# A change to a kernel

A Trainium2 kernel in Tile for eight cores. Each change is traced through the code before it is run; then its result is given, and at the end why.

## The inputs

From the reference program:

~~~python
D_MODEL = 1024
BATCH = 1
SEQ = 1024
DEPTH = 1
HEAD_DIM = 64
DILATIONS = (1, 4, 16)
KEYS_PER_QUERY = 128
WINDOWS = tuple(KEYS_PER_QUERY * d for d in DILATIONS)
N_GROUPS = len(DILATIONS)
HEADS_PER_GROUP = 4
ATT_HEADS = N_GROUPS * HEADS_PER_GROUP
ATT_WIDTH = ATT_HEADS * HEAD_DIM
ATT_OUT_WIDTH = HEADS_PER_GROUP * HEAD_DIM
QUERY_BLOCK = 64
N_BUCKETS = 32
MAX_DISTANCE = WINDOWS[-1]
RWKV_HEADS = D_MODEL // HEAD_DIM
RWKV_WIDTH = RWKV_HEADS * HEAD_DIM
DECAY_LORA = 64
ICLR_LORA = 64
GATE_LORA = 128
RWKV_COLS = 3 * RWKV_WIDTH + DECAY_LORA + ICLR_LORA + GATE_LORA
N_BRANCHES = 2
IN_COLS = 3 * ATT_WIDTH + RWKV_COLS + N_BRANCHES * D_MODEL
D_FF = 4 * D_MODEL
NORM_EPS = 1e-6
LN_X_EPS = 64e-5
L2_EPS = 1e-12
kernel_name = "hybrid_dilated_attn_rwkv7_gated_block"
_drawn_inputs = setup_float32
def setup_float32(seed: int = 0) -> dict:
    key = jax.random.key(0)
    ks = jax.random.split(key, 32)
    L = DEPTH
    nrm = lambda k, shape, scale: jax.random.normal(k, shape, jnp.float32) * scale
    gain = lambda k, shape: 1.0 + 0.05 * jax.random.normal(k, shape, jnp.float32)
    return {
        "x": nrm(ks[0], (BATCH, SEQ, D_MODEL), 1.0),
        "rel_bias": nrm(ks[1], (N_BUCKETS, ATT_HEADS), 0.2),
        "norm_mix_pre": gain(ks[2], (L, D_MODEL)),
        "norm_mix_post": gain(ks[3], (L, D_MODEL)),
        "norm_ffn_pre": gain(ks[4], (L, D_MODEL)),
        "norm_ffn_post": gain(ks[5], (L, D_MODEL)),
        "w_in": nrm(ks[6], (L, D_MODEL, IN_COLS), D_MODEL ** -0.5),
        "b_gate": nrm(ks[7], (L, N_BRANCHES * D_MODEL), 0.02),
        "shift_mu": jax.random.uniform(ks[8], (L, RWKV_COLS), jnp.float32),
        "w0": jax.random.uniform(ks[9], (L, RWKV_WIDTH), jnp.float32, -6.0, 1.0),
        "w_w2": nrm(ks[10], (L, DECAY_LORA, RWKV_WIDTH), 0.1 * DECAY_LORA ** -0.5),
        "a0": nrm(ks[11], (L, RWKV_WIDTH), 0.1),
        "w_a2": nrm(ks[12], (L, ICLR_LORA, RWKV_WIDTH), 0.5 * ICLR_LORA ** -0.5),
        "w_g2": nrm(ks[13], (L, GATE_LORA, RWKV_WIDTH), GATE_LORA ** -0.5),
        "k_k": 0.85 + 0.05 * jax.random.normal(ks[14], (L, RWKV_WIDTH), jnp.float32),
        "k_a": gain(ks[15], (L, RWKV_WIDTH)),
        "r_k": nrm(ks[16], (L, RWKV_HEADS, HEAD_DIM), 0.1),
        "ln_x_w": gain(ks[17], (L, RWKV_WIDTH)),
        "ln_x_b": nrm(ks[18], (L, RWKV_WIDTH), 0.02),
        "w_att_branch": nrm(ks[19], (L, ATT_OUT_WIDTH, D_MODEL), ATT_OUT_WIDTH ** -0.5),
        "w_rwkv_branch": nrm(ks[20], (L, RWKV_WIDTH, D_MODEL), RWKV_WIDTH ** -0.5),
        "w_out": nrm(ks[21], (L, D_MODEL, D_MODEL), D_MODEL ** -0.5),
        "w_ffn1": nrm(ks[22], (L, D_MODEL, D_FF), D_MODEL ** -0.5),
        "w_ffn2": nrm(ks[23], (L, D_FF, D_MODEL), D_FF ** -0.5),
    }
def setup_float32(seed=0):
    import zlib
    import numpy as np
    out = dict(_drawn_inputs(seed))
    spreads = {}
    factors = {'b_gate': 8.0, 'w_w2': 8.0, 'ln_x_b': 4.038}
    for name, (base, spread) in spreads.items():
        noise = np.random.default_rng([zlib.crc32(name.encode()), seed]).standard_normal(out[name].shape)
        drawn = base * np.exp(spread * noise) if base else spread * noise
        out[name] = __import__('jax').numpy.asarray(drawn.astype(out[name].dtype))
    for name, factor in factors.items():
        out[name] = (out[name] * factor).astype(out[name].dtype)
    return out
def setup_inputs():
    return {k: jnp.asarray(v).astype(jnp.bfloat16) for k, v in setup_float32(0).items()}
~~~

## The kernel

This version passes the check below. Parts that the changes do not touch are left out, as marked.

~~~python
import math
import ml_dtypes
import numpy as np
import concourse.bass as bass
from concourse import mybir
BF = mybir.dt.bfloat16
F32 = mybir.dt.float32
ACTF = mybir.ActivationFunctionType
ALU = mybir.AluOpType
AX = mybir.AxisListType
GROUPS = [list(range(8))]
C8 = ("core_a", "core_b", "hbm")
NEG = -1.0e30
DILS = (1, 4, 16)
STARTS = [0, 1, 2, 3, 4, 5, 6, 7, 8, 9, 10, 11, 12, 13, 14, 15, 16, 22, 30, 40, 54, 73, 99,
          134, 182, 246, 332, 450, 609, 825, 1117, 1513]
LVEC = (1280, 384, 384)
def input_shard_spec():
    return {
        "w0": (None, C8),
        "a0": (None, C8),
        "w_w2": (None, None, C8),
# ... lines 23 to 35 left out
    def lvl(b):
        return (((r // (2 * b)) == (c // (2 * b))) & ((r // b) % 2 == 0) & ((c // b) % 2 == 1)).astype(np.float32)
    def lvl_t(b):
        return (((r // (2 * b)) == (c // (2 * b))) & ((r // b) % 2 == 1) & ((c // b) % 2 == 0)).astype(np.float32)
    same = (i[:, None] // 64) == (i[None, :] // 64)
# ... lines 41 to 74 left out
def kernel(tc, ins, outs):
    nc = tc.nc
    pe, act, dve, pool, sp = nc.tensor, nc.scalar, nc.vector, nc.gpsimd, nc.sync
    PS = bass.MemoryType.PSUM
# ... lines 79 to 83 left out
    bias_dram = nc.dram_tensor("bias_vecs", [1, sum(LVEC)], BF)
    from contextlib import ExitStack
    with ExitStack() as ctx:
        cp = ctx.enter_context(tc.tile_pool(name="const", bufs=1))
        wp = ctx.enter_context(tc.tile_pool(name="wbig", bufs=4, side="right"))
        psa = ctx.enter_context(tc.tile_pool(name="psa", bufs=2, space=PS))
        psb = ctx.enter_context(tc.tile_pool(name="psb", bufs=3, space=PS))
        psc = ctx.enter_context(tc.tile_pool(name="psc", bufs=1, space=PS))
        def A():
            return psa.tile([128, 1024], F32, name="pa", tag="pa")
        def B(dt=F32):
            return psb.tile([128, 512] if dt is F32 else [128, 1024], dt, name="pb", tag="pb")
        p2 = ctx.enter_context(ExitStack())
        pp = p2.enter_context(tc.tile_pool(name="rw", bufs=1))
        p1 = ctx.enter_context(ExitStack())
        rp = p1.enter_context(tc.tile_pool(name="prep", bufs=1, side="right"))
        xp = p2.enter_context(tc.tile_pool(name="proj", bufs=1))
        p0 = ExitStack()
        x0 = p0.enter_context(tc.tile_pool(name="xload", bufs=1))
        def coll(*pairs):
            outs_ = [p[0] for p in pairs]
            with tc.collective(replica_groups=GROUPS, shared_outs=outs_, sems=1) as cc:
                (rsem,) = cc.sems
                inc = 0
                for o, i, kw in pairs:
                    inc += cc.remote_dma_broadcast_einops(o, i, remote_sem=rsem, **kw)
                cc.wait_inc(rsem, inc, acquire=outs_)
        warm = cp.tile([128, 128], BF, name="warm")
        pool.memset(warm[:], 0.0)
        mhalf = cp.tile([128, 16], F32, name="mhalf")
        pool.memset(mhalf[:], -0.5)
        pw = cp.tile([128, 1], F32, name="pw")
        pool.memset(pw[:], 1.0)
        pool.tensor_tensor(pw[:], pw[:], mhalf[:, 0:1], ALU.pow)
        wps = psb.tile([128, 512], F32, name="pb", tag="pb")
        for _ in range(40):
            pe.matmul(wps[:, 0:128], warm[:], warm[:], start=True, stop=True)
        lnb10 = cp.tile([128, 1], F32, name="lnb10")
        pool.memset(lnb10[:], 10.0 * math.log(2.0))
        rstm = rp.tile([128, 512], BF, name="rstm")
        pool.memset(rstm[:], 1.0)
        pool.memset(rstm[:].rearrange("p (c t) -> p c t", t=64)[:, :, 0:1], 0.0)
        EL = rp.tile([128, 16, 66], BF, name="EL")
        pool.memset(EL[:, :, 0:1], 1.0)
        NCC = 4 * 128 + 11 * 64 + 8
        cst = cp.tile([128, NCC], BF, name="cst")
        sp.dma_start(out=cst[:, 0:128], in_=c_const[:, 0:128])
        prow1 = cp.tile([8, 128], BF, name="prow1")
        pool.dma_start(out=prow1[:], in_=ins["norm_mix_pre"][0, :].rearrange("(a b) -> a b", a=8))
        xt = [x0.tile([128, 1024], BF, name=f"x{n}") for n in range(8)]
# ... lines 134 to 137 left out
        GC = R0 + 3328
        prow = cp.tile([28, 128], BF, name="prow")
# ... lines 140 to 150 left out
        wl = xp.tile([128, 8, 256], BF, name="wl")
        sp.dma_start(out=wl[:], in_=w_in[0, :, R0 + 3072:R0 + 3328].rearrange("(k p) c -> p k c", p=128))
        sp.dma_start(out=cst[:, 128:], in_=c_const[:, 128:])
        wr = xp.tile([128, 3, 8, 128], BF, name="wr")
        for j in (1, 0, 2):
            sp.dma_start(out=wr[:, j], in_=w_in[0, :, bass.ds(pid * 128 + R0 + j * 1024, 128)].rearrange("(k p) c -> p k c", p=128))
        relb = cp.tile([33, 3], BF, name="relb")
# ... lines 158 to 160 left out
        oh = [x0.tile([33, 1024], BF, name="oh0", tag="oh", bufs=1), x0.tile([33, 1024], BF, name="oh1", tag="oh1", bufs=1)]
# ... lines 162 to 165 left out
        def K(i):
            return cst[:, 512 + i * 64:512 + (i + 1) * 64]
# ... lines 168 to 172 left out
        wlo2 = cp.tile([128, 128], BF, name="wlo2")
        sp.dma_start(out=wlo2[0:64, :], in_=ins["w_w2"][0, :, :])
        sp.dma_start(out=wlo2[64:128, :], in_=ins["w_a2"][0, :, :])
        wg2 = cp.tile([128, 128], BF, name="wg2")
        sp.dma_start(out=wg2[:], in_=ins["w_g2"][0, :, :])
        wg = xp.tile([128, 8, 256], BF, name="wg")
        sp.dma_start(out=wg[:], in_=w_in[0, :, bass.ds(pid * 256 + GC, 256)].rearrange("(k p) c -> p k c", p=128))
        AORD = [(0, 0), (0, 1), (0, 2), (1, 1), (1, 2), (1, 0), (2, 1), (2, 2), (2, 0)]
        wa = xp.tile([128, 8, 576], BF, name="wa")
# ... lines 182 to 184 left out
        lnwb = cp.tile([128, 2, 128], BF, name="lnwb")
# ... lines 186 to 188 left out
        def wtile(pl, src, kk):
            t = pl.tile([128, kk, 4096 // kk], BF, name="wb", tag="wb")
            sp.dma_start(out=t[:], in_=src.rearrange("(k p) c -> p k c", p=128))
            return t
# ... lines 193 to 197 left out
        def wload(pl, n):
            for _ in range(n):
                wts.append(wtile(pl, *wsrc[len(wts)]))
        ssq = cp.tile([128, 9], F32, name="ssq")
        rst = cp.tile([128, 9], F32, name="rst")
        def rsq(dst, src, n, eps):
            pool.tensor_scalar(dst, src, 1.0 / 1024, eps, ALU.mult, ALU.add)
            pool.tensor_tensor(dst, dst, mhalf[:, 0:n], ALU.pow)
        hT = xp.tile([128, 8, 1024], BF, name="hT")
        diag = x0.tile([128, 8, 128], BF, name="diag")
        lnw_ = cp.tile([128, 1], F32, name="lnwarm")
# ... lines 209 to 211 left out
        gmix = cp.tile([128, 8], F32, name="gmix")
        dve.tensor_copy(gmix[:], pt1[:, 0:8])
        for _ in range(44):
# ... lines 215 to 225 left out
        def evac_scaled(i, out, in_, scale_ap):
            if i % 2 == 0:
                act.activation(out, in_, ACTF.Copy, scale=scale_ap)
            else:
                dve.tensor_scalar(out, in_, scale_ap, None, ALU.mult)
# ... lines 231 to 240 left out
        par_t = cp.tile([128, 28], F32, name="par_t")
        dve.tensor_copy(par_t[:], pt[:, 0:28])
        omu = cp.tile([128, 5], F32, name="omu")
        dve.tensor_scalar(omu[:], par_t[:, 0:5], -1.0, 1.0, ALU.mult, ALU.add)
        hb = cp.tile([128, 2], F32, name="hb")
        dve.tensor_scalar(hb[:], par_t[:, 5:7], 0.5, None, ALU.mult)
        hbg = cp.tile([128, 2], F32, name="hbg")
        dve.tensor_scalar(hbg[:], par_t[:, 26:28], 0.5, None, ALU.mult)
        kac = cp.tile([128, 2], F32, name="kac")
# ... lines 250 to 252 left out
        hrk = cp.tile([128, 2], BF, name="hrk")
        dve.tensor_scalar(hrk[:], hind, par_t[:, 9:10], None, ALU.mult)
        HT = [slice(0, 512), slice(512, 1024)]
        def shift(src, mi, out, hf):
            o = out if out.shape[1] == 512 else out[:, HT[hf]]
            f1 = rp.tile([128, 512], BF, name="f1", tag="f1", bufs=3)
            act.activation(f1[:], src[hf], ACTF.Copy, scale=omu[:, mi:mi + 1])
            dve.scalar_tensor_tensor(o[:, 1:512], src[hf][:, 0:511], par_t[:, mi:mi + 1], f1[:, 1:512], ALU.mult, ALU.add)
            if hf == 0:
                pool.tensor_copy(o[:, 0:1], f1[:, 0:1])
            else:
                dve.scalar_tensor_tensor(o[:, 0:1], src[0][:, 511:512], par_t[:, mi:mi + 1], f1[:, 0:1], ALU.mult, ALU.add)
        def proj(w):
            ts = [A()[:, 0:512], B()[:]]
            for nf in range(2):
                for k in range(8):
                    pe.matmul(ts[nf], w[:, k], hT[:, k, HT[nf]], start=(k == 0), stop=(k == 7))
            return ts
        def T2(name):
            return rp.tile([128, 1024], BF, name=name)
        def tmp(name, dt=BF):
            return rp.tile([128, 512] if dt is BF else [128, 1024], dt, name=name, tag="tmp" if dt is BF else "tmpf", bufs=11 if dt is BF else 3)
        kx, vx = T2("kx"), T2("vx")
        hs = range(2)
        AR = pp.tile([128, 8, 2, 128], BF, name="AR")
        EmL, ta, btl, ktl, rk, sg = T2("EmL"), T2("ta"), T2("btl"), T2("ktl"), T2("rk"), T2("sg")
        eLC = pp.tile([128, 16], F32, name="eLC")
# ... lines 280 to 290 left out
        for hf in hs:
            ss = psc.tile([128, 512], F32, name="pc", tag="pc")
# ... lines 293 to 301 left out
        for i, parts in enumerate((((0, 0, 512), (0, 512, 512)), ((0, 0, 256), (1, 256, 256), (1, 512, 128), (2, 640, 384)))):
            bvec = x0.tile([1, 1024], BF, name="bvec", tag="bvec", bufs=2)
            for nf in range(2):
                ps = psc.tile([128, 512], F32, name="pc", tag="pc")
# ... lines 306 to 328 left out
        for hf in hs:
# ... lines 330 to 339 left out
            def ar(i):
                return AR[:, bs, i, :].rearrange("p b (c t) -> p b c t", t=64)
            def b3(ap):
                return ap.rearrange("p (b c t) -> p b c t", c=2, t=64)
            def el(off):
                return EL[:].rearrange("p (b c) t -> p b c t", c=2)[:, bs, :, off:off + 64]
# ... lines 346 to 354 left out
        v1 = rp.tile([128, 1024], BF, name="v1")
# ... lines 356 to 358 left out
        lsend = rp.tile([128, 128], BF, name="lsend")
        p0.close()
        p3 = p2.enter_context(tc.tile_pool(name="units", bufs=1))
        bt12 = {}
        def bt0_load(r, a):
            t = pp.tile([128, 640], BF, name="bt0", tag="bt0", bufs=4)
            n0 = 512 + 128 * a
            sp.dma_start(out=t[:, 0:n0], in_=bass.AP(bias_dram, 131 - 128 * a - 2 * r, [[4, 128], [1, n0]]))
            return t
        for a in range(2):
            n1 = 128 + 128 * a
            t = pp.tile([128, 2, n1], BF, name=f"bt12_{a}")
# ... lines 371 to 375 left out
        def hown(k):
            return hT[:, k, :].rearrange("p (i r q) -> p r i q", r=2, q=2)[:, :, :, bass.ds(par, 1)]
        def attn_proj(c0, m, scale, name):
            ps = A()
            for k in range(8):
                pe.matmul(ps[0:m, 0:512].rearrange("p (r i) -> p r i", r=2), wa[:, k, c0:c0 + m], hown(k)[:, :, :, 0], start=(k == 0), stop=(k == 7))
            ts = []
            for i, sc in enumerate(scale):
                t = pp.tile([64, 512], BF, name=f"{name}{i}")
                act.activation(t[:], ps[64 * i:64 * i + 64, 0:512], ACTF.Copy, scale=sc)
                ts.append(t)
            return ts
        q0, q1 = attn_proj(0, 128, (0.125, 0.125), "t1")
        q2, k1 = attn_proj(128, 128, (0.125, 1.0), "t2")
        def U(name):
            return p3.tile([128, 16, 64], BF, name=name, tag="u", bufs=14)
        def K4(name, shape, dt=BF):
            return p3.tile(shape, dt, name=name, tag="k4", bufs=4)
        H = [slice(0, 64), slice(64, 128)]
        def m2(mask2, n):
            return mask2.rearrange("p (a c) -> p a c", a=1).broadcast_to([128, n, mask2.shape[1]])
        def uv(t, h):
            return t[:].rearrange("p (b h) c -> p b h c", h=2)[:, :, h, :]
        def v3(ap, n):
            return ap.rearrange("p (b c) -> p b c", b=n)
        btl_b = lambda b: btl[:, b * 128:(b + 1) * 128]
        ktl_b = lambda b: ktl[:, b * 128:(b + 1) * 128]
        QB = [range(0, 4), range(4, 8)]
        QS = [slice(0, 4), slice(4, 8)]
        QU = [slice(0, 8), slice(8, 16)]
        Nm, T_, TT_, RB = U("Nm"), U("T_"), U("TT_"), U("RB")
        Bt = K4("Bt", [128, 16, 128])
        KR = K4("KR", [128, 16, 2, 64])
        vt, be, ke = U("vt"), U("be"), U("ke")
        flq = lambda tl, q: tl[:, QU[q], :].rearrange("p b c -> p (b c)")
        for q in range(2):
# ... lines 412 to 418 left out
            psn = [B(), psc.tile([128, 512], F32, name="pc", tag="pc")]
# ... lines 420 to 430 left out
        def premask(lv):
            t = U("NL")
            for q in range(2):
                (dve if lv == 2 else pool).tensor_tensor(t[:, QU[q]], Nm[:, QU[q]], m2(m_lvl[lv], 8), ALU.mult)
            return t
# ... lines 436 to 440 left out
        lrec = rp.tile([128, 8, 128], BF, name="lrec")
        AG = dict(repeat="R p f -> S p R f")
        coll((lrec[:], lsend[:], AG))
        lr1 = [lrec[:, 0:4].rearrange("p r f -> p (r f)"), lrec[:, 4:8].rearrange("p r f -> p (r f)")]
        v12 = pp.tile([128, 4, 128], BF, name="v12")
        v0 = pp.tile([128, 8, 64], BF, name="v0")
        k0 = pp.tile([64, 1024], BF, name="k0")
        k2_ = pp.tile([64, 512], BF, name="k2_")
# ... lines 449 to 469 left out
        oT = pp.tile([64, 8, 2, 32], BF, name="oT")
        def att_tile(r, a):
# ... lines 472 to 493 left out
            mx = pp.tile([128, 4], F32, name="mx", tag="mx", bufs=2)
            P = pp.tile([128, 1152], BF, name="P", tag="P", bufs=1)
            sm = pp.tile([128, 4], F32, name="sm", tag="sm", bufs=2)
            if a == 0:
                dve.reduce_max(mx[:, 2:3], sA[:, 0:nk], AX.X, negate=True)
                act.activation(P[:, 0:nk], sA[:, 0:nk], ACTF.Exp, bias=mx[:, 2:3], accum_out=sm[:, 2:3])
            else:
                dve.reduce_max(mx[:, 0:1], sA[:, 0:wA], AX.X)
                dve.reduce_max(mx[:, 1:2], sb, AX.X)
                dve.reduce_max(mx[:, 2:3], mx[:, 0:2], AX.X, negate=True)
                act.activation(P[:, 0:wA], sA[:, 0:wA], ACTF.Exp, bias=mx[:, 2:3], accum_out=sm[:, 0:1])
                act.activation(P[:, wA:nk], sb, ACTF.Exp, bias=mx[:, 2:3], accum_out=sm[:, 1:2])
            yield
            if a == 1:
# ... lines 508 to 511 left out
            PT = pp.tile([128, 9, 128], BF, name="PT", tag="PT", bufs=1)
            pt_ = psa.tile([128, 2048], BF, name="pt", tag="pa")
            for j in range(nb):
                pe.transpose(pt_[:, j * 128:(j + 1) * 128], P[:, j * 128:(j + 1) * 128], ident)
            yield
            m = min(nb, 8)
            act.activation(PT[:, 0:m, :].rearrange("p a b -> p (a b)"), pt_[:, 0:m * 128], ACTF.Copy)
            if nb > 8:
                dve.tensor_copy(PT[:, 8, :], pt_[:, 1024:1152])
            yield
            po = sA
            for j in range(nb):
                if j < n0 // 128:
                    vb = v0[:, 3 * a + j, :]
                elif j < wA // 128:
                    vb = v12[:, r * 2 + j - n0 // 128, 64:128]
                else:
                    vb = v12[:, r * 2 + j - wA // 128, 0:64]
                pe.matmul(po[0:64, 0:128], vb, PT[:, j, :], start=(j == 0), stop=(j == nb - 1))
            dve.tensor_copy(oT[:, 4 * a:4 * a + 4, r, :], po[0:64, 0:128].rearrange("p (s i) -> p s i", s=4))
            yield
        gsend = pp.tile([128, 8, 2, 128], BF, name="gsend")
        def gate(j):
            ps = A()
            for nf in range(2):
                for k in range(8):
                    pe.matmul(ps[:, HT[nf]], wg[:, k, j * 128:(j + 1) * 128], hT[:, k, HT[nf]], start=(k == 0), stop=(k == 7))
                    if k == 7:
                        act.activation(gsend[:, nf * 4:nf * 4 + 4, j, :], ps[:, HT[nf]].rearrange("p (s f) -> p s f", s=4), ACTF.Tanh, scale=0.5, bias=hbg[:, j:j + 1])
                    yield
        for hf in hs:
            lo = 1 - hf
            pool.tensor_tensor(v1[:, hf * 512 + lo:hf * 512 + 512], v1[:, hf * 512 + lo:hf * 512 + 512], vraw[:, hf * 512 + lo - 1:hf * 512 + 511], ALU.add)
        def side_work(q):
            psn = [B(), B()]
            for b in QB[q]:
                for h in range(2):
                    for c in range(2):
                        pe.matmul(psn[h][H[c], (b % 4) * 128:(b % 4 + 1) * 128], ktl_b(b)[H[h], H[c]], AR[H[h], b, :, H[c]], start=True, stop=True, skip_group_check=True)
            for h in range(2):
                act.activation(KR[:].rearrange("p (b h) a c -> p b h (a c)", h=2)[:, QS[q], h, :], v3(psn[h][:], 4), ACTF.Copy)
            pool.tensor_tensor(KR[:, QU[q], 0, :], KR[:, QU[q], 0, :], m2(m_upneg, 8), ALU.mult)
            pool.tensor_tensor(KR[:, QU[q], 1, :], KR[:, QU[q], 1, :], m2(m_upinc, 8), ALU.mult)
            pool.tensor_tensor(RB[:, QU[q]], RB[:, QU[q]], m2(m_upinc, 8), ALU.mult)
            yield
            for src, dst in ((lambda b: vx[:, b * 128:(b + 1) * 128], vt), (lambda b: AR[:, b, 0, :], None), (btl_b, be), (ktl_b, ke)):
                ps = B(BF)
                for j, b in enumerate(QB[q]):
                    pe.transpose(ps[:, j * 128:(j + 1) * 128], src(b), ident)
                if dst is None:
                    act.activation(Bt[:, QU[q], 0:64], ps[:, 0:512].rearrange("p (u i) -> p u i", i=64), ACTF.Copy, scale=-1.0)
                else:
                    act.activation(flq(dst, q), ps[:, 0:512], ACTF.Copy)
                yield
            ps = B()
            for j in range(8):
                u = q * 8 + j
                for c in range(2):
                    pe.matmul(ps[H[c], j * 64:(j + 1) * 64], KR[H[c], u, 0, :], vt[H[c], u, :], start=True, stop=True, skip_group_check=True)
            act.activation(Bt[:, QU[q], 64:128], v3(ps[:], 8), ACTF.Copy)
            yield
        def both(*gens):
            gens = list(gens)
            while gens:
                for g in list(gens):
                    try:
                        next(g)
                        yield
                    except StopIteration:
                        gens.remove(g)
        def serial(*gens):
            for g in gens:
                yield from g
        def fill(g, n=1):
            for _ in range(n):
                next(g, None)
        back = both(serial(side_work(0), side_work(1)), serial(vproj(), att_tile(0, 0), att_tile(1, 0), att_tile(0, 1), att_tile(1, 1)))
        gates = serial(gate(0), gate(1))
        for lv in (2, 4, 8, 16, 32):
            NL = NLn
            NLn = premask(2 * lv) if lv < 32 else None
            G = U("G")
            Tn = U("Tn") if lv < 32 else None
            TTn = U("TTn")
            for q in range(2):
                ps = B()
                for j in range(8):
                    u = q * 8 + j
                    for c in range(2):
                        pe.matmul(ps[H[c], j * 64:(j + 1) * 64], NL[H[c], u, :], TT_[H[c], u, :], start=True, stop=True, skip_group_check=True)
                act.activation(flq(G, q), ps[:], ACTF.Copy)
            fill(back, 2)
            for q in range(2):
                ps = B()
                for j in range(8):
                    u = q * 8 + j
                    for c in range(2):
                        pe.matmul(ps[H[c], j * 64:(j + 1) * 64], T_[H[c], u, :], G[H[c], u, :], start=True, stop=True, skip_group_check=True)
                dve.tensor_tensor(flq(TTn, q), ps[:], flq(TT_, q), ALU.add)
                if Tn is not None:
                    ps = B()
                    if q == 1:
                        pe.matmul(ps[:], ident, flq(T_, q), start=True, stop=False, skip_group_check=True)
                    for j in range(8):
                        u = q * 8 + j
                        for c in range(2):
                            pe.matmul(ps[H[c], j * 64:(j + 1) * 64], G[H[c], u, :], T_[H[c], u, :], start=(q == 0), stop=True, skip_group_check=True)
                    if q == 1:
                        act.activation(flq(Tn, q), ps[:], ACTF.Copy)
                    else:
                        dve.tensor_tensor(flq(Tn, q), ps[:], flq(T_, q), ALU.add)
                fill(back, 2)
            T_, TT_ = Tn, TTn
            if lv == 16:
                for hf in range(2):
                    shift(lr1, 4, sg[:], hf)
                act.activation(sg[:], sg[:], ACTF.Tanh, scale=0.5)
                pool.tensor_scalar(sg[:], sg[:], 0.5, 0.5, ALU.mult, ALU.add)
                bps = B()
                for b in range(8):
                    pe.matmul(bps[:, b * 2:b * 2 + 2], rk[:, b * 128:(b + 1) * 128], hrk[:], start=True, stop=True)
                bon = p3.tile([128, 16], F32, name="bon")
                dve.tensor_copy(bon[:], bps[:, 0:16])
                gt, lg, pre = U("gt"), U("lg"), U("pre")
                pool.tensor_tensor(pre[:], vt[:], bon[:].rearrange("p (u o) -> p u o", o=1).broadcast_to([128, 16, 64]), ALU.mult)
                r8 = lambda t: t[:].rearrange("p (b h) i -> p b (h i)", h=2)
                pool.tensor_tensor(r8(pre), r8(pre), m2(lnb, 8), ALU.add)
                for hf in range(2):
                    gps = B()
                    for j in range(4):
                        b = hf * 4 + j
                        pe.matmul(gps[:, j * 128:(j + 1) * 128], sg[:, b * 128:(b + 1) * 128], wg2[:], start=True, stop=True)
                    act.activation(r8(gt)[:, QS[hf], :], v3(gps[:], 4), ACTF.Copy)
                pool.tensor_tensor(pre[:], pre[:], gt[:], ALU.mult)
                pool.tensor_tensor(r8(lg), r8(gt), m2(lnw, 8), ALU.mult)
        p1.close()
        wpb = ctx.enter_context(tc.tile_pool(name="wbigb", bufs=5, side="right"))
        watt = wpb.tile([64, 4, 1024], BF, name="watt", tag="wb")
        sp.dma_start(out=watt[:], in_=ins["w_att_branch"][0, :, :].rearrange("(h p) c -> p h c", p=64))
        wload(wpb, 4)
        x_own = wpb.tile([128, 1024], BF, name="x_own", bufs=1)
        act.dma_start(out=x_own[:], in_=ins["x"][0, bass.ds(pid * 128, 128), :])
        gpost = wpb.tile([128, 2, 1024], BF, name="gpost", bufs=1)
        act.dma_start(out=gpost[:, 0], in_=ins["norm_mix_post"][0:1, :].broadcast_to([128, 1024]))
        act.dma_start(out=gpost[:, 1], in_=ins["norm_ffn_post"][0:1, :].broadcast_to([128, 1024]))
        fill(back, 99)
        PQ = K4("PQ", [128, 16, 128])
        Ms = U("Ms")
        De = K4("De", [128, 16, 64], F32)
        S = U("S")
        pool.memset(S[:, 0, :], 0.0)
        Rp = p3.tile([128, 8, 128], BF, name="Rp", tag="u", bufs=14)
        orw, yn = U("orw"), U("yn")
        st = p3.tile([128, 16, 6], F32, name="st")
        mv = p3.tile([128, 16, 2], F32, name="mv")
        rr = p3.tile([128, 16], F32, name="rr")
        nmr = p3.tile([128, 16], F32, name="nmr")
        ysb = {}
        quad = {}
        def cb(ap):
            return ap.rearrange("p (b c) j -> p c b j", c=2)
        def pq_mm(i):
            quad[i] = B()
            for j in range(4):
                u = i * 4 + j
                for c in range(2):
                    pe.matmul(quad[i][H[c], j * 128:(j + 1) * 128], TT_[H[c], u, :], Bt[H[c], u, :], start=True, stop=True, skip_group_check=True)
        def pq_evac(i):
            o = PQ[:, i * 4:i * 4 + 4, :].rearrange("p b c -> p (b c)")
            if i == 0:
                act.activation(o[:, 0:256], quad[i][:, 0:256], ACTF.Copy)
                dve.tensor_copy(o[:, 256:512], quad[i][:, 256:512])
            else:
                act.activation(o, quad[i][:], ACTF.Copy)
        def qv(i, k):
            return quad[i][:].rearrange("p (c k b j) -> p k c b j", c=2, k=4, b=2)[:, k]
        def qs(i, k, c, b):
            o = c * 512 + k * 128 + (b % 2) * 64
            return quad[i][:, o:o + 64]
        def md_mm(i):
            quad[i] = A()
            for b in (2 * i, 2 * i + 1):
                for h in range(2):
                    u = 2 * b + h
                    for c in range(2):
                        pe.matmul(qs(i, 0, c, b)[H[h]], PQ[H[c], u, 0:64], be[H[c], u, :], start=True, stop=True, skip_group_check=True)
            for b in (2 * i, 2 * i + 1):
                for h in range(2):
                    u = 2 * b + h
                    for c in range(2):
                        pe.matmul(qs(i, 1, c, b)[H[h]], be[H[c], u, :], PQ[H[c], u, 64:128], start=True, stop=False, skip_group_check=True)
                    for c in range(2):
                        pe.matmul(qs(i, 1, c, b)[H[h]], ke[H[c], u, :], vt[H[c], u, :], start=False, stop=True, skip_group_check=True)
        def md_evac(i):
            cs = slice(4 * i, 4 * i + 4)
            act.activation(cb(Ms[:, cs]), qv(i, 0), ACTF.Copy)
            dve.tensor_tensor(cb(De[:, cs]), qv(i, 1), cb(eLC[:, cs].rearrange("p (c o) -> p c o", o=1)).broadcast_to([128, 2, 2, 64]), ALU.mult)
        def r_mm(i):
            for b in (2 * i, 2 * i + 1):
                for h in range(2):
                    u = 2 * b + h
                    for c in range(2):
                        pe.matmul(qs(i, 2, c, b)[H[h]], PQ[H[c], u, 0:64], RB[H[c], u, :], start=True, stop=True, skip_group_check=True)
        def r_evac(i):
            bs = slice(2 * i, 2 * i + 2)
            v = lambda ap: ap.rearrange("p b (c t) -> p c b t", c=2)
            dve.tensor_tensor(v(Rp[:, bs, :]), qv(i, 2), v(AR[:, bs, 1, :]), ALU.add)
        yis = {}
        def y_mm(b):
            if b == 0:
                ysb[0], ysb[1] = B(), B()
            col = slice(b * 64, b * 64 + 64)
            for h in range(2):
                u = 2 * b + h
                for c in range(2):
                    pe.matmul(ysb[h][H[c], col], RB[H[c], u, :], PQ[H[c], u, 64:128], start=True, stop=False, skip_group_check=True)
                for c in range(2):
                    pe.matmul(ysb[h][H[c], col], KR[H[c], u, 1, :], vt[H[c], u, :], start=False, stop=True, skip_group_check=True)
        def y_evac(i):
            yis[i] = pp.tile([128, 2, 2, 64], F32, name="yi", tag="bt0", bufs=4)
            for h in range(2):
                act.activation(yis[i][:, :, h, :], v3(ysb[h][:, i * 128:i * 128 + 128], 2), ACTF.Copy)
        def yv(u):
            return yis[u // 4][:, u // 2 % 2, u % 2, :]
        def post_mm(b):
            if b == 0:
                ysb[2] = A()
            for h in range(2):
                for c in range(2):
                    o = h * 512 + b * 64
                    pe.matmul(ysb[2][H[c], o:o + 64], Rp[H[h], b, H[c]], S[H[h], 2 * b + c, :], start=True, stop=True, skip_group_check=True)
        def y_add(b0, b1):
            v = yis[b0 // 2][:, b0 % 2:b0 % 2 + b1 - b0].rearrange("p b h i -> p h b i")
            dve.tensor_tensor(v, v, ysb[2][:].rearrange("p (h b i) -> p h b i", h=2, i=64)[:, :, b0:b1], ALU.add)
        micro = []
        def pop(n):
            for _ in range(min(n, len(micro))):
                micro.pop(0)()
        def post(b0, b1, late):
            u0, u1 = 2 * b0, 2 * b1
            us = slice(u0, u1)
            micro.append(lambda: y_add(b0, b1))
            for u in range(u0, u1):
                micro.append(lambda u=u: dve.bn_stats(st[:, u, :], yv(u)))
                micro.append(lambda u=u: dve.bn_aggr(mv[:, u, :], st[:, u, :]))
            def scale():
                pool.tensor_scalar(rr[:, us], mv[:, us, 1], 1.0, 64e-5, ALU.mult, ALU.add)
                pool.tensor_tensor(rr[:, us], rr[:, us], mhalf[:, 0:u1 - u0], ALU.pow)
                if not late:
                    pool.tensor_scalar(nmr[:, us], mv[:, us, 0], -1.0, None, ALU.mult)
                    pool.tensor_tensor(nmr[:, us], nmr[:, us], rr[:, us], ALU.mult)
                    for u in range(u0, u1):
                        act.activation(yn[:, u, :], yv(u), ACTF.Identity, scale=rr[:, u:u + 1], bias=nmr[:, u:u + 1])
                    pool.tensor_tensor(yn[:, us, :], yn[:, us, :], lg[:, us, :], ALU.mult)
                    pool.tensor_tensor(orw[:, us, :], yn[:, us, :], pre[:, us, :], ALU.add)
            micro.append(scale)
            if late:
                for u in range(u0, u1):
                    micro.append(lambda u=u: dve.scalar_tensor_tensor(yn[:, u, :], yv(u), mv[:, u, 0:1], lg[:, u, :], ALU.subtract, ALU.mult))
                for u in range(u0, u1):
                    micro.append(lambda u=u: dve.scalar_tensor_tensor(orw[:, u, :], yn[:, u, :], rr[:, u:u + 1], pre[:, u, :], ALU.mult, ALU.add))
        EN = mybir.EngineType
        with tc.manual_schedule(engines={EN.PE, EN.DVE, EN.Activation}):
            pq_mm(0)
            pq_evac(0)
            md_mm(0)
            md_evac(0)
            cps = psc.tile([128, 8, 64], F32, name="pc", tag="pc")
            dve.tensor_copy(S[:, 1, :], De[:, 0, :])
            pe_work = {1: (lambda: r_mm(0), lambda: pq_mm(1)), 2: (lambda: md_mm(1),), 3: (lambda: r_mm(1), lambda: y_mm(0)),
                       4: (lambda: y_mm(1), lambda: pq_mm(2)), 5: (lambda: post_mm(0), lambda: post_mm(1)),
                       6: (lambda: md_mm(2),), 7: (lambda: r_mm(2), lambda: y_mm(2)), 8: (lambda: y_mm(3), lambda: pq_mm(3)),
                       9: (lambda: post_mm(2), lambda: post_mm(3)), 10: (lambda: md_mm(3),),
                       11: (lambda: r_mm(3), lambda: y_mm(4)), 12: (lambda: y_mm(5), lambda: post_mm(4), lambda: post_mm(5)),
                       13: (lambda: y_mm(6), lambda: y_mm(7)), 14: (lambda: post_mm(6),)}
            evac = {1: (lambda: r_evac(0), lambda: pq_evac(1)), 2: (lambda: md_evac(1),), 3: (lambda: r_evac(1),),
                    4: (lambda: pq_evac(2),), 5: (lambda: y_evac(0), lambda: post(0, 2, False)), 6: (lambda: md_evac(2),), 7: (lambda: r_evac(2),),
                    8: (lambda: pq_evac(3),), 9: (lambda: y_evac(1), lambda: post(2, 4, False)), 10: (lambda: md_evac(3),), 11: (lambda: r_evac(3),),
                    12: (lambda: y_evac(2), lambda: post(4, 6, True)), 13: (lambda: y_evac(3),), 14: (lambda: post(6, 7, True),)}
            for c in range(1, 15):
                ps = cps[:, c % 8, :]
                for h in range(2):
                    pe.matmul(ps[H[h]], Ms[H[h], c, :], S[H[h], c, :], start=True, stop=True, skip_group_check=True)
                dve.scalar_tensor_tensor(De[:, c, :], S[:, c, :], eLC[:, c:c + 1], De[:, c, :], ALU.mult, ALU.add)
                for f in pe_work[c]:
                    f()
                dve.scalar_tensor_tensor(S[:, c + 1, :], ps, eLC[:, c:c + 1], De[:, c, :], ALU.mult, ALU.add)
                for f in evac.get(c, ()):
                    f()
                pop(3 if c < 14 else 0)
            post_mm(7)
            post(7, 8, True)
            pop(99)
        oall = cp.tile([64, 8, 64], BF, name="oall")
        A2A = dict(rearrange="R p S f -> S p R f")
        coll((oall[:], oT[:].rearrange("p s r i -> p s (r i)"), A2A))
        rall = cp.tile([128, 8, 128], BF, name="rall")
        coll((rall[:], orw[:].rearrange("p (b h) i -> p b (h i)", h=2), A2A))
        fill(gates, 99)
        thg = cp.tile([128, 16, 128], BF, name="thg")
        coll((thg[:].rearrange("p (r j) f -> p r (j f)", j=2), gsend[:].rearrange("p s j f -> p s (j f)"), A2A))
        att_n = cp.tile([64, 4, 128], BF, name="att_n")
        for h in range(4):
            act.activation(att_n[:, h, :].rearrange("k (i r p) -> k p r i", r=2, p=2),
                             oall[:, 2 * h:2 * h + 2, :].rearrange("k p (r i) -> k p r i", r=2), ACTF.Copy)
        m0 = thg[:, 0:8]
        pa = A()
        for m in range(8):
            for h in range(4):
                pe.matmul(pa[:, m * 128:(m + 1) * 128], watt[:, h, m * 128:(m + 1) * 128], att_n[:, h, :], start=(h == 0), stop=(h == 3))
        fl2 = lambda ap: ap.rearrange("p a b -> p (a b)")
        dve.scalar_tensor_tensor(fl2(m0), fl2(thg[:, 0:8]), 1.0, pa[:], ALU.add, ALU.mult)
        p2.close()
        wp2 = ctx.enter_context(tc.tile_pool(name="wbig2", bufs=11, side="right"))
# ... lines 826 to 828 left out
        tp = ctx.enter_context(tc.tile_pool(name="tail", bufs=1))
        rT = tp.tile([128, 8, 128], BF, name="rT")
        for hf in range(2):
# ... lines 832 to 834 left out
            if hf == 0:
                act.activation(fl2(rT[:, 0:4]), ps[:, 0:512], ACTF.Copy)
            else:
                dve.tensor_copy(fl2(rT[:, 4:8]), ps[:, 0:512])
        mT = tp.tile([128, 8, 128], BF, name="mT")
        for m4 in range(4):
            pr = B()
            for j in range(2):
                m = m4 * 2 + j
                for k in range(8):
                    pe.matmul(pr[:, j * 128:(j + 1) * 128], wrw[k // 4][:, k % 4, m * 128:(m + 1) * 128], rT[:, k, :], start=(k == 0), stop=(k == 7))
            ms = slice(m4 * 2, m4 * 2 + 2)
            m1 = tp.tile([128, 256], BF, name="m1", tag="m1", bufs=2)
            dve.scalar_tensor_tensor(m1[:], fl2(thg[:, 8 + m4 * 2:10 + m4 * 2]), 1.0, pr[:, 0:256], ALU.add, ALU.mult)
# ... lines 849 to 853 left out
        tst = tp.tile([128, 16], F32, name="tst")
        jk = fl2(rT[:])
        def col(i):
            return tst[:, i:i + 1]
        pog = tp.tile([128, 1024], BF, name="pog")
        def sq_and_gain(ps, g, out, i):
            for nf in range(2):
                act.activation(jk[:, HT[nf]], ps[:, HT[nf]], ACTF.Square, accum_out=col(i + nf))
                dve.tensor_tensor(out[:, HT[1 - nf]], ps[:, HT[1 - nf]], gpost[:, g, HT[1 - nf]], ALU.mult)
            dve.tensor_tensor(col(i), col(i), col(i + 1), ALU.add)
        sq_and_gain(po, 0, pog, 0)
        pool.tensor_scalar(col(2), col(0), 0.25 / 1024, 1e-6, ALU.mult, ALU.add)
        pool.tensor_tensor(col(2), col(2), mhalf[:, 0:1], ALU.pow)
        dg2 = tp.tile([128, 128], BF, name="dg2")
        dve.tensor_scalar(dg2[:], ident, col(2), 0.5, ALU.mult, ALU.mult)
        h2T = tp.tile([128, 8, 128], BF, name="h2T")
        for k4 in range(2):
            ps = B()
            for j in range(4):
                k = k4 * 4 + j
                pe.matmul(ps[:, j * 128:(j + 1) * 128], x_own[:, k * 128:(k + 1) * 128], ident, start=True, stop=False)
                pe.matmul(ps[:, j * 128:(j + 1) * 128], pog[:, k * 128:(k + 1) * 128], dg2[:], start=False, stop=True)
            gn = par_t[:, 18 + k4 * 4:22 + k4 * 4].rearrange("p (a o) -> p a o", o=1)
            if k4 == 0:
                dve.tensor_tensor(h2T[:, 0:4], v3(ps[:], 4), gn.broadcast_to([128, 4, 128]), ALU.mult)
            else:
                for j in range(4):
                    act.activation(h2T[:, 4 + j, :], ps[:, j * 128:(j + 1) * 128], ACTF.Copy, scale=par_t[:, 22 + j:23 + j])
        x1 = tp.tile([128, 1024], F32, name="x1")
        dve.tensor_scalar(col(3), col(2), 0.5, None, ALU.mult)
        dve.scalar_tensor_tensor(x1[:], pog[:], col(3), x_own[:], ALU.mult, ALU.add)
        act.activation(jk, x1[:], ACTF.Square, accum_out=col(4))
        dve.tensor_scalar(col(5), col(4), 1.0 / 1024, 1e-6, ALU.mult, ALU.add)
        dve.reciprocal(col(6), col(5))
        dve.tensor_tensor(col(7), col(6), col(6), ALU.mult)
        dve.tensor_scalar(col(7), col(7), 1.0 / 1024, None, ALU.mult)
        hff = tp.tile([128, 32, 128], BF, name="hff")
        for j in range(8):
# ... lines 892 to 895 left out
            rl = tp.tile([128, 512], BF, name="rl", tag="rl", bufs=2)
# ... lines 897 to 902 left out
        pfg = tp.tile([128, 1024], F32, name="pfg")
        sq_and_gain(pf, 1, pfg, 8)
        pool.tensor_scalar(col(10), col(8), col(7), 1e-6, ALU.mult, ALU.add)
        pool.tensor_tensor(col(10), col(10), mhalf[:, 0:1], ALU.pow)
        dve.tensor_tensor(col(11), col(10), col(6), ALU.mult)
        res = v3(pog[:], 2)
        for nf in range(2):
            dve.scalar_tensor_tensor(res[:, nf], pfg[:, HT[nf]], col(11), x1[:, HT[nf]], ALU.mult, ALU.add)
            every = wp.tile([128, 8, 512], BF, name="every", tag="wb")
            coll((every[:], res[:, nf], AG))
            for n in range(8):
                (sp if n % 2 == 0 else act).dma_start(out=outs[0][0, n * 128:(n + 1) * 128, HT[nf]], in_=every[:, n, :])
~~~

## The check

Each version is built for the chip and then run in the instruction-level simulator with its race detector on. The run must end, and the outputs must be finite and agree with the reference within bounds. A version can fail by a data race, a semaphore race, a deadlock, NaN or inf, wrong values, a read of memory that it has not written, or a refusal by the build. The simulator fills memory that was never written with NaN and refuses most reads of bytes that still belong to an earlier tile. Tile gives a tile its slot at its first write; tiles of one tag take their slots in the order in which the code first writes them, while other ready work may be reordered; a deadlock over slots is found when the kernel is built.

## Change 1, to the kernel above

~~~diff
--- before.py
+++ after.py
@@ -667,7 +667,7 @@
         rr = p3.tile([128, 16], F32, name="rr")
         nmr = p3.tile([128, 16], F32, name="nmr")
         ysb = {}
-        quad = {}
+        quad, md = {}, {}
         def cb(ap):
             return ap.rearrange("p (b c) j -> p c b j", c=2)
         def pq_mm(i):
@@ -684,12 +684,12 @@
             else:
                 act.activation(o, quad[i][:], ACTF.Copy)
         def qv(i, k):
-            return quad[i][:].rearrange("p (c k b j) -> p k c b j", c=2, k=4, b=2)[:, k]
+            return md[i][:].rearrange("p (c k b j) -> p k c b j", c=2, k=4, b=2)[:, k]
         def qs(i, k, c, b):
             o = c * 512 + k * 128 + (b % 2) * 64
-            return quad[i][:, o:o + 64]
+            return md[i][:, o:o + 64]
         def md_mm(i):
-            quad[i] = A()
+            md[i] = A()
             for b in (2 * i, 2 * i + 1):
                 for h in range(2):
                     u = 2 * b + h
@@ -702,9 +702,11 @@
                         pe.matmul(qs(i, 1, c, b)[H[h]], be[H[c], u, :], PQ[H[c], u, 64:128], start=True, stop=False, skip_group_check=True)
                     for c in range(2):
                         pe.matmul(qs(i, 1, c, b)[H[h]], ke[H[c], u, :], vt[H[c], u, :], start=False, stop=True, skip_group_check=True)
-        def md_evac(i):
+        def ms_evac(i):
             cs = slice(4 * i, 4 * i + 4)
             act.activation(cb(Ms[:, cs]), qv(i, 0), ACTF.Copy)
+        def de_evac(i):
+            cs = slice(4 * i, 4 * i + 4)
             dve.tensor_tensor(cb(De[:, cs]), qv(i, 1), cb(eLC[:, cs].rearrange("p (c o) -> p c o", o=1)).broadcast_to([128, 2, 2, 64]), ALU.mult)
         def r_mm(i):
             for b in (2 * i, 2 * i + 1):
@@ -713,10 +715,7 @@
                     for c in range(2):
                         pe.matmul(qs(i, 2, c, b)[H[h]], PQ[H[c], u, 0:64], RB[H[c], u, :], start=True, stop=True, skip_group_check=True)
         def r_evac(i):
-            bs = slice(2 * i, 2 * i + 2)
-            v = lambda ap: ap.rearrange("p b (c t) -> p c b t", c=2)
-            dve.tensor_tensor(v(Rp[:, bs, :]), qv(i, 2), v(AR[:, bs, 1, :]), ALU.add)
-        yis = {}
+            act.activation(Rp[:, 2 * i:2 * i + 2, :].rearrange("p b (c t) -> p c b t", c=2), qv(i, 2), ACTF.Copy)
         def y_mm(b):
             if b == 0:
                 ysb[0], ysb[1] = B(), B()
@@ -724,84 +723,72 @@
             for h in range(2):
                 u = 2 * b + h
                 for c in range(2):
-                    pe.matmul(ysb[h][H[c], col], RB[H[c], u, :], PQ[H[c], u, 64:128], start=True, stop=False, skip_group_check=True)
+                    pe.matmul(ysb[h][H[c], col], RB[H[c], u, :], PQ[H[c], u, 64:128], start=(b == 0), stop=False, skip_group_check=True)
                 for c in range(2):
-                    pe.matmul(ysb[h][H[c], col], KR[H[c], u, 1, :], vt[H[c], u, :], start=False, stop=True, skip_group_check=True)
-        def y_evac(i):
-            yis[i] = pp.tile([128, 2, 2, 64], F32, name="yi", tag="bt0", bufs=4)
-            for h in range(2):
-                act.activation(yis[i][:, :, h, :], v3(ysb[h][:, i * 128:i * 128 + 128], 2), ACTF.Copy)
+                    pe.matmul(ysb[h][H[c], col], KR[H[c], u, 1, :], vt[H[c], u, :], start=False, stop=False, skip_group_check=True)
         def yv(u):
-            return yis[u // 4][:, u // 2 % 2, u % 2, :]
+            return ysb[u % 2][:, (u // 2) * 64:(u // 2) * 64 + 64]
         def post_mm(b):
-            if b == 0:
-                ysb[2] = A()
-            for h in range(2):
-                for c in range(2):
-                    o = h * 512 + b * 64
-                    pe.matmul(ysb[2][H[c], o:o + 64], Rp[H[h], b, H[c]], S[H[h], 2 * b + c, :], start=True, stop=True, skip_group_check=True)
-        def y_add(b0, b1):
-            v = yis[b0 // 2][:, b0 % 2:b0 % 2 + b1 - b0].rearrange("p b h i -> p h b i")
-            dve.tensor_tensor(v, v, ysb[2][:].rearrange("p (h b i) -> p h b i", h=2, i=64)[:, :, b0:b1], ALU.add)
-        micro = []
-        def pop(n):
-            for _ in range(min(n, len(micro))):
-                micro.pop(0)()
-        def post(b0, b1, late):
-            u0, u1 = 2 * b0, 2 * b1
+            for w in (Rp[:, b], AR[:, b, 1]):
+                for h in range(2):
+                    for c in range(1 if b == 0 else 0, 2):
+                        pe.matmul(yv(2 * b + h)[H[c]], w[H[h], H[c]], S[H[h], 2 * b + c, :], start=False, stop=True, skip_group_check=True)
+        def stats(*us):
+            for u in us:
+                dve.bn_stats(st[:, u, :], yv(u))
+            for u in us:
+                dve.bn_aggr(mv[:, u, :], st[:, u, :])
+        def scale(u0, u1):
             us = slice(u0, u1)
-            micro.append(lambda: y_add(b0, b1))
+            pool.tensor_scalar(rr[:, us], mv[:, us, 1], 1.0, 64e-5, ALU.mult, ALU.add)
+            pool.tensor_tensor(rr[:, us], rr[:, us], mhalf[:, 0:u1 - u0], ALU.pow)
+        def norm(u0, u1):
+            us = slice(u0, u1)
+            pool.tensor_scalar(nmr[:, us], mv[:, us, 0], -1.0, None, ALU.mult)
+            pool.tensor_tensor(nmr[:, us], nmr[:, us], rr[:, us], ALU.mult)
             for u in range(u0, u1):
-                micro.append(lambda u=u: dve.bn_stats(st[:, u, :], yv(u)))
-                micro.append(lambda u=u: dve.bn_aggr(mv[:, u, :], st[:, u, :]))
-            def scale():
-                pool.tensor_scalar(rr[:, us], mv[:, us, 1], 1.0, 64e-5, ALU.mult, ALU.add)
-                pool.tensor_tensor(rr[:, us], rr[:, us], mhalf[:, 0:u1 - u0], ALU.pow)
-                if not late:
-                    pool.tensor_scalar(nmr[:, us], mv[:, us, 0], -1.0, None, ALU.mult)
-                    pool.tensor_tensor(nmr[:, us], nmr[:, us], rr[:, us], ALU.mult)
-                    for u in range(u0, u1):
-                        act.activation(yn[:, u, :], yv(u), ACTF.Identity, scale=rr[:, u:u + 1], bias=nmr[:, u:u + 1])
-                    pool.tensor_tensor(yn[:, us, :], yn[:, us, :], lg[:, us, :], ALU.mult)
-                    pool.tensor_tensor(orw[:, us, :], yn[:, us, :], pre[:, us, :], ALU.add)
-            micro.append(scale)
-            if late:
-                for u in range(u0, u1):
-                    micro.append(lambda u=u: dve.scalar_tensor_tensor(yn[:, u, :], yv(u), mv[:, u, 0:1], lg[:, u, :], ALU.subtract, ALU.mult))
-                for u in range(u0, u1):
-                    micro.append(lambda u=u: dve.scalar_tensor_tensor(orw[:, u, :], yn[:, u, :], rr[:, u:u + 1], pre[:, u, :], ALU.mult, ALU.add))
+                act.activation(yn[:, u, :], yv(u), ACTF.Identity, scale=rr[:, u:u + 1], bias=nmr[:, u:u + 1])
+            pool.tensor_tensor(yn[:, us, :], yn[:, us, :], lg[:, us, :], ALU.mult)
+            pool.tensor_tensor(orw[:, us, :], yn[:, us, :], pre[:, us, :], ALU.add)
+        def late1(*us):
+            for u in us:
+                dve.scalar_tensor_tensor(yn[:, u, :], yv(u), mv[:, u, 0:1], lg[:, u, :], ALU.subtract, ALU.mult)
+        def late2(*us):
+            for u in us:
+                dve.scalar_tensor_tensor(orw[:, u, :], yn[:, u, :], rr[:, u:u + 1], pre[:, u, :], ALU.mult, ALU.add)
+        steps = {
+            1: ([(md_mm, 1)], [(r_evac, 0)]),
+            2: ([(y_mm, 2), (y_mm, 3), (pq_mm, 2)], [(ms_evac, 1), (de_evac, 1), (pq_evac, 2)]),
+            3: ([(r_mm, 1), (post_mm, 0), (post_mm, 1), (fill, gates, 1)], []),
+            4: ([(fill, gates, 3)], [(r_evac, 1), (stats, 0, 1)]),
+            5: ([(md_mm, 2)], [(stats, 2, 3)]),
+            6: ([(y_mm, 4), (y_mm, 5), (pq_mm, 3)], [(scale, 0, 4), (ms_evac, 2), (de_evac, 2), (pq_evac, 3)]),
+            7: ([(r_mm, 2), (post_mm, 2), (post_mm, 3), (fill, gates, 1)], []),
+            8: ([(fill, gates, 2)], [(r_evac, 2), (norm, 0, 4), (stats, 4, 5)]),
+            9: ([(md_mm, 3)], [(stats, 6, 7)]),
+            10: ([(y_mm, 6), (y_mm, 7), (r_mm, 3)], [(scale, 4, 8), (ms_evac, 3), (de_evac, 3), (r_evac, 3)]),
+            11: ([(post_mm, 4), (post_mm, 5), (fill, gates, 2)], []),
+            12: ([(fill, gates, 2)], [(norm, 4, 8), (stats, 8, 9)]),
+            13: ([(post_mm, 6), (fill, gates, 2)], [(stats, 10, 11), (scale, 8, 12)]),
+            14: ([], [(late1, 8, 9), (stats, 12, 13), (scale, 12, 14)]),
+        }
+        def run(ops):
+            for f, *args in ops:
+                f(*args)
         EN = mybir.EngineType
         with tc.manual_schedule(engines={EN.PE, EN.DVE, EN.Activation}):
-            pq_mm(0)
-            pq_evac(0)
-            md_mm(0)
-            md_evac(0)
+            run([(pq_mm, 0), (pq_mm, 1), (pq_evac, 0), (md_mm, 0), (ms_evac, 0), (de_evac, 0), (pq_evac, 1), (y_mm, 0), (y_mm, 1), (r_mm, 0)])
             cps = psc.tile([128, 8, 64], F32, name="pc", tag="pc")
             dve.tensor_copy(S[:, 1, :], De[:, 0, :])
-            pe_work = {1: (lambda: r_mm(0), lambda: pq_mm(1)), 2: (lambda: md_mm(1),), 3: (lambda: r_mm(1), lambda: y_mm(0)),
-                       4: (lambda: y_mm(1), lambda: pq_mm(2)), 5: (lambda: post_mm(0), lambda: post_mm(1)),
-                       6: (lambda: md_mm(2),), 7: (lambda: r_mm(2), lambda: y_mm(2)), 8: (lambda: y_mm(3), lambda: pq_mm(3)),
-                       9: (lambda: post_mm(2), lambda: post_mm(3)), 10: (lambda: md_mm(3),),
-                       11: (lambda: r_mm(3), lambda: y_mm(4)), 12: (lambda: y_mm(5), lambda: post_mm(4), lambda: post_mm(5)),
-                       13: (lambda: y_mm(6), lambda: y_mm(7)), 14: (lambda: post_mm(6),)}
-            evac = {1: (lambda: r_evac(0), lambda: pq_evac(1)), 2: (lambda: md_evac(1),), 3: (lambda: r_evac(1),),
-                    4: (lambda: pq_evac(2),), 5: (lambda: y_evac(0), lambda: post(0, 2, False)), 6: (lambda: md_evac(2),), 7: (lambda: r_evac(2),),
-                    8: (lambda: pq_evac(3),), 9: (lambda: y_evac(1), lambda: post(2, 4, False)), 10: (lambda: md_evac(3),), 11: (lambda: r_evac(3),),
-                    12: (lambda: y_evac(2), lambda: post(4, 6, True)), 13: (lambda: y_evac(3),), 14: (lambda: post(6, 7, True),)}
             for c in range(1, 15):
                 ps = cps[:, c % 8, :]
                 for h in range(2):
                     pe.matmul(ps[H[h]], Ms[H[h], c, :], S[H[h], c, :], start=True, stop=True, skip_group_check=True)
                 dve.scalar_tensor_tensor(De[:, c, :], S[:, c, :], eLC[:, c:c + 1], De[:, c, :], ALU.mult, ALU.add)
-                for f in pe_work[c]:
-                    f()
+                run(steps[c][0])
                 dve.scalar_tensor_tensor(S[:, c + 1, :], ps, eLC[:, c:c + 1], De[:, c, :], ALU.mult, ALU.add)
-                for f in evac.get(c, ()):
-                    f()
-                pop(3 if c < 14 else 0)
-            post_mm(7)
-            post(7, 8, True)
-            pop(99)
+                run(steps[c][1])
+            run([(post_mm, 7), (late1, 10, 11), (stats, 14, 15), (scale, 14, 16), (late1, 14, 15, 12, 13), (late2, 8, 9, 10, 11, 12, 13, 14, 15)])
         oall = cp.tile([64, 8, 64], BF, name="oall")
         A2A = dict(rearrange="R p S f -> S p R f")
         coll((oall[:], oT[:].rearrange("p s r i -> p s (r i)"), A2A))
~~~

### Trace

1. Hunks in order.
- `quad = {}` becomes `quad, md = {}, {}`. `quad` keeps the `B()` tiles and `md` takes the `A()` tiles. `qv` and `qs` index `md`.
- `md_evac` splits into `ms_evac` (ACT, into `Ms`) and `de_evac` (DVE, into `De`).
- `r_evac` becomes an ACT copy of block k=2 into `Rp`, without adding `AR`.
- `y_mm`: `start=(b == 0)`, never `stop`. `y_evac`, the `yi` tiles and `ysb[2]` go. `yv` reads the `ysb` PSUM banks.
- `post_mm` accumulates into `ysb` with weights `Rp` and then `AR`, skipping c=0 at b=0.
- `post` and the `micro` queue become `stats`, `scale`, `norm`, `late1`, `late2`.
- A `steps` table replaces `pe_work` and `evac`, and adds `(fill, gates, n)`.

2. Do the `pb` slots suffice? There are three. First writes run: `quad[0]`, `quad[1]`, `ysb[0]`, `ysb[1]`, `quad[2]`, `quad[3]`. When `y_mm(0)` runs, `pq_evac(0)` and `pq_evac(1)` already stand before it, so two slots are obtainable. The `ysb` pair then holds two slots to the end. `quad[2]` (step 2) takes the third and is released by `pq_evac(2)` in the same step. `quad[3]` (step 6) takes it again. Slots come from a free pool, and each needed release precedes the request in program order. This closes.

3. Do the two `pa` slots suffice now that a gate runs inside? `md[0]` is in the prologue and `md[1]` at step 1. The gate's `ps=A()` is at step 3 and needs `md[0]` released; its last reader is `r_evac(0)` in step 1. Fills are 1+3+1+2+2+2+2 = 13, while `gate(0)` yields 16 times, so its tile stays held past step 14. `md[2]` at step 5 needs `md[1]`, whose last reader is `r_evac(1)` in step 4, after `r_mm(1)` in step 3. `md[3]` at step 9 needs `md[2]`, last read by `r_evac(2)` in step 8. `gate(1)` comes after the loop, when `md[3]` is free. No wait points forward in a queue, so no deadlock.

4. Gate contents: the eighth call comes in step 11 (7 calls by step 8), which issues the `Tanh` ACT read of bank 0; calls 9 to 13 go on in bank 1. `wg`, `hT`, `hbg` and `gsend` are allocated before the loop, and the pools of `wg`, `hT` and `gsend` close later at `p2.close()`. The open accumulation group shares its bank with no other group.

5. Are the written-bits right in `ysb`? `y_mm(0)` issues `start=True` for h=0 at partitions 0–63, then 64–127, and likewise in `ysb[1]`. By the Trainium skill's PSUM page this clears the whole 2 KiB bank over the quadrants written. Each bank × quadrant gets exactly one `start`. The KR matmul then adds on columns 0–63. At b=2, columns 128–191 have clear bits, so the RB matmul overwrites and the KR matmul adds. At b=7, columns 448–511 behave alike. No later `start=True` touches these banks. `post_mm` finds set bits and adds. Right.

6. Block (b=0, c=0) never receives `stop=True`, because `range(1 if b == 0 else 0, 2)` skips it. Its omitted term is a product with `S[:, 0, :]`, which `pool.memset(S[:, 0, :], 0.0)` makes zero. The same PSUM page says `last_mm` has no effect and that a synchronised read in mid-group is allowed; every one of these matmuls carries `skip_group_check=True`.

7. Algebra: formerly `Rp = R + AR` multiplied S, and the result was added to y. Now `Rp`·S and `AR`·S accumulate separately in fp32. `AR[:, b, 1]` is [128,128]; its slice `[H[h], H[c]]` has K rows H[h], matching `S[H[h], 2b+c]`, and its output is 64 rows at H[c]. `yv(2b+h)` is `ysb[h]` at column 64b, the place that `y_mm` uses. The new `r_evac` has both sides [128,2,2,64]. The values agree.

8. Is each operand written in time? PQ 0–7 are evacuated in the prologue: `y_mm(0,1)` read 0–3, and `md_mm(1)` and `y_mm(2,3)` read 4–7. `pq_evac(2)` (step 2) precedes `md_mm(2)` (5), `y_mm(4,5)` (6) and `r_mm(2)` (7). `pq_evac(3)` (6) precedes `md_mm(3)` (9) and `y_mm(6,7)` (10). Ms and De 4–7 come at step 2 for c=4, 8–11 at step 6, 12–15 at step 10 for c=12. `post_mm(1)` in step 3 needs `S[3]`, written at c=2. `post_mm(3)` in 7 needs `S[7]` (c=6) and `Rp` from `r_evac(1)` (4). `post_mm(5)` in 11 needs `S[11]` (c=10). `post_mm(6)` in 13 needs `S[13]` (c=12). `post_mm(7)` after the loop needs `S[15]` (c=14). All present.

9. Statistics: units 0–3 in steps 4–5, `scale` 6, `norm` 8. Units 4–7 in 8–9, 10, 12. Units 8–11 in 12–13, `scale` 13. Units 12–13 in 14, and 14–15 in the tail. `late1` covers 8,9 then 10,11 then 14,15,12,13; `late2` covers 8–15. Each follows its `post_mm`, and all of `orw` is written.

10. Legality: `bn_stats` reads fp32 PSUM on DVE; `late1` has one PSUM tensor, with `lg` in SBUF. `scale` and `norm` on Pool touch only `mv`, `rr`, `mhalf`, `nmr`, `yn`, `lg`, `pre`, `orw`, all SBUF. `mhalf[:, 0:4]` fits.

11. Can reads of `ysb` collide with PE writes or with each other? ACT `norm(0,4)` and DVE `stats(4,5)` share a bank in step 8, and `late1(10,11)` follows `post_mm(7)`. These are two-engine pairs on one tile, which Tile serialises by bank in program order. Closed.

12. Row tiles: `y_mm` writes `ysb[0][H[1]]` from row tile 64, and `post_mm` h=0 writes it from row tile 0. The old code gave the latter its own banks. The Trainium skill's PSUM page says that writes from different row tiles into one bank × quadrant collide when simultaneous. Between `y_mm(3)` and `post_mm(0)` stand `pq_mm(2)`, the c=3 chain pair and `r_mm(1)`, which use both row tiles. Between `y_mm(5)` and `post_mm(2)` stand `pq_mm(3)`, the chain and `r_mm(2)`; between `y_mm(7)` and `post_mm(4)`, `r_mm(3)` and the chain. The TensorE page states that matmuls start and end in program order. An intervening row-0 matmul therefore ends no earlier than the `y_mm` write, and `post_mm` streams behind it on that row tile. Inside `post_mm`, bank h gets only row tile h. No overlap follows, though no semaphore orders the pair.

13. Weighing: slots, bits, order and coverage close. The riskiest new access is `post_mm` into the `ysb` banks; `start=(b == 0)` closes its accumulation, and the interposed `pq_mm`/`r_mm` close the row-tile overlap. The residual risk is a detector that demands a semaphore there. The forecast is a pass.

Verdict before the run: it passes the check (chance of passing: 80 in 100).

### Result

The version failed with a data race.

~~~text
concourse.bass_interp.WorkerRaceCondition: Worker process crashed during simulation: 1 (exit code 1), 2 (exit code 1), 3 (exit code 1), 4 (exit code 1), 5 (exit code 1), 6 (exit code 1), 7 (exit code 1), 8 (exit code 1)
Worker 1 raised bass_rust.PsumBankConflict: PSUM bank conflict (core 0): PE WRITE(pb_1874) and the earlier PE WRITE(pb_1874) both use PSUM bank 5, partitions 64-95, and nothing orders them: the earlier instruction is PE instruction #2364 and engine PE is only synchronized with PE instructions through #2340. PSUM collision: two Tensor Engine matmuls from different row tiles (stationary operands at SBUF partitions 64 and 0, tiling mode 64x64) write the same PSUM bank quadrant (partitions 64-127 and 64-127) without ordering. The PE array runs different row tiles of one tiling mode concurrently; o [cut]
Prior Instruction I-1946 :  PE Matmult out=[dt.float32@pb_1874_set+32960:[[512, 64], [1, 64]]] in=[dt.bfloat16@vt_703_set+65920:[[1024, 64], [1, 64]], dt.bfloat16@KR_702_set+131904:[[2048, 64], [1, 64]]] start_tensor_calc=False stop_tensor_calc=False tile_size=(64, 64) tile_position=(64, 64) ldweights=False  layer=timed_kernel
Current Instruction I-1975 :  PE Matmult out=[dt.float32@pb_1874_set+32768:[[512, 64], [1, 64]]] in=[dt.bfloat16@S_1815_set+64:[[1024, 64], [1, 64]], dt.bfloat16@Rp_1817_set+64:[[1024, 64], [1, 64]]] start_tensor_calc=False stop_tensor_calc=True tile_size=(64, 64) tile_position=(0, 64) ldweights=False  layer=timed_kernel
Prior Instruction Traceback:
File "kernel.py", line 788, in kernel
run(steps[c][0])
File "kernel.py", line 777, in run
f(*args)
File "kernel.py", line 728, in y_mm
pe.matmul(ysb[h][H[c], col], KR[H[c], u, 1, :], vt[H[c], u, :], start=False, stop=False, skip_group_check=True)
Current I
~~~

## Trying a fix

The message, cut after "concurrently; o", pairs two PE writes to `pb_1874`. The prior one, #2364, is `y_mm(3)`'s `KR` matmul from row tile 64 (column 192); the current one is `post_mm(0)`'s `Rp` matmul from row tile 0, reading `S[:, 1]`. Both write partitions 64-127 of `ysb[0]`. Step 3's chain matmul waits for `S[3]`, so PE knows only step 2's chain pair, #2340, issued before `y_mm(3)`. The change set this off by putting `post_mm` into the `y_mm` banks; steps 7 and 11 repeat the slip. Step 12 of the trace took queue order for ordering between row tiles. A repair must supply a PE-DVE-PE wait covering the last `y_mm`. Delaying `post_mm` one step uses the existing `S` chain and keeps direct accumulation; separate banks would undo it.

~~~diff
--- before.py
+++ after.py
@@ -760,14 +760,14 @@
             1: ([(md_mm, 1)], [(r_evac, 0)]),
             2: ([(y_mm, 2), (y_mm, 3), (pq_mm, 2)], [(ms_evac, 1), (de_evac, 1), (pq_evac, 2)]),
-            3: ([(r_mm, 1), (post_mm, 0), (post_mm, 1), (fill, gates, 1)], []),
-            4: ([(fill, gates, 3)], [(r_evac, 1), (stats, 0, 1)]),
+            3: ([(r_mm, 1), (fill, gates, 1)], []),
+            4: ([(post_mm, 0), (post_mm, 1), (fill, gates, 3)], [(r_evac, 1), (stats, 0, 1)]),
             5: ([(md_mm, 2)], [(stats, 2, 3)]),
             6: ([(y_mm, 4), (y_mm, 5), (pq_mm, 3)], [(scale, 0, 4), (ms_evac, 2), (de_evac, 2), (pq_evac, 3)]),
-            7: ([(r_mm, 2), (post_mm, 2), (post_mm, 3), (fill, gates, 1)], []),
-            8: ([(fill, gates, 2)], [(r_evac, 2), (norm, 0, 4), (stats, 4, 5)]),
+            7: ([(r_mm, 2), (fill, gates, 1)], []),
+            8: ([(post_mm, 2), (post_mm, 3), (fill, gates, 2)], [(r_evac, 2), (norm, 0, 4), (stats, 4, 5)]),
             9: ([(md_mm, 3)], [(stats, 6, 7)]),
             10: ([(y_mm, 6), (y_mm, 7), (r_mm, 3)], [(scale, 4, 8), (ms_evac, 3), (de_evac, 3), (r_evac, 3)]),
-            11: ([(post_mm, 4), (post_mm, 5), (fill, gates, 2)], []),
-            12: ([(fill, gates, 2)], [(norm, 4, 8), (stats, 8, 9)]),
+            11: ([(fill, gates, 2)], []),
+            12: ([(post_mm, 4), (post_mm, 5), (fill, gates, 2)], [(norm, 4, 8), (stats, 8, 9)]),
             13: ([(post_mm, 6), (fill, gates, 2)], [(stats, 10, 11), (scale, 8, 12)]),
             14: ([], [(late1, 8, 9), (stats, 12, 13), (scale, 12, 14)]),
~~~

Chain pairs 3, 7 and 11 follow the `y_mm` calls; DVE waits for them before writing `S[4]`, `S[8]` and `S[12]`, and the next chain pair waits for those before `post_mm`. Returns to `y_mm` at steps 6 and 10 are likewise covered by pairs 5 and 9. Statistics still follow their sums, and slot order and counts are unchanged. The remaining risk is a hidden second fault, such as the missing `stop` at b=0, or a numeric bound. Chance of passing: 86 in 100.

The patched version passed the check.

The run confirms that the patched version passes, though it was not run on a chip. The patch cures the fault: each move from `y_mm` to `post_mm` now has a chain pair and an `S` write that the PE waits for. It gives up one step of distance between six `post_mm` calls and their `stats`. Direct accumulation in `ysb` stays. The delays at steps 7 and 11 were never tested alone, so their need rests on the code. The wait need not run through DVE, as the text before the patch has it: any wait on the PE that covers the last `y_mm` matmul, through ACT for instance, would order the pair.

## Why change 1 failed

The rule comes from the message, and the Trainium skill's PSUM page agrees: matmuls from different row tiles may not write one bank quadrant at the same time, and software must order them. Before the change, `post_mm` wrote `ysb[2] = A()`, other banks than `y_mm`.

Harm on a chip is unclear: real overlap costs error 1004 or wrong sums, but 22 in-order matmuls stand between the two that the message names.

The trace in hindsight. Step 12 found the exact pair, then closed it: "An intervening row-0 matmul therefore ends no earlier than the `y_mm` write". It took in-order start and end on one queue as the ordering between row tiles, although the PSUM page it cited leaves that to software synchronisation. It even wrote "no semaphore orders the pair" and went on to a pass. What should have been traced is the newest matmul whose completion the PE had waited for. The same question would have shown a repeat at `y_mm(5)` with `post_mm(2)` and at `y_mm(7)` with `post_mm(4)`; the patched version delays `post_mm` there too. Step 13 repeated the mistake by naming the interposed matmuls as what closes the overlap. The gate count of 13 and the written-bits argument hold.

To carry over. Where matmuls write one PSUM bank, as when separate banks are merged into one accumulator, list each one's row tile per bank quadrant. Where two of one tiling mode differ, find a wait or an explicit drain on the PE that covers the earlier matmul, since program order with other matmuls between is not accepted as ordering.
